# A change to a kernel

A Trainium2 kernel in raw Bass. Each change is traced through the code before it is run; then its result is given, and at the end why.

## The inputs

From the reference program:

~~~python
D_MODEL = 1024
BATCH = 1
SEQ = 512
DEPTH = 2
N_MIXERS = 2
HEAD_DIM_A = 64
DIL_GROUPS = ((128, 1), (512, 4), (2048, 16))
HEADS_PER_GROUP_A = 6
N_HEADS_A = HEADS_PER_GROUP_A * len(DIL_GROUPS)
WIDTH_A = N_HEADS_A * HEAD_DIM_A
N_BUCKETS = 32
T5_MAX_DISTANCE = 1024
N_HEADS_B = 16
QK_NOPE_DIM = 64
QK_ROPE_DIM = 32
V_HEAD_DIM = 64
Q_LORA_RANK = 256
KV_LORA_RANK = 128
WIDTH_B = N_HEADS_B * V_HEAD_DIM
IN_B = Q_LORA_RANK + KV_LORA_RANK + QK_ROPE_DIM + WIDTH_B
ROPE_THETA = 10000.0
Q_BLOCK = 128
DEPTH_A = (DEPTH + N_MIXERS - 1) // N_MIXERS
DEPTH_B = DEPTH // N_MIXERS
DEEPNORM_ALPHA = (2.0 * DEPTH) ** 0.25
DEEPNORM_BETA = (8.0 * DEPTH) ** -0.25
LN_EPS = 1e-5
RMS_EPS = 1e-6
NEG_INF = -1e30
N_META = 16
D_RNN = D_MODEL
LRU_HEADS = 16
LRU_HEAD_DIM = D_RNN // LRU_HEADS
CONV_A = 4
LRU_C = 8.0
D_CONV = D_MODEL
CONV_B = 3
N_GROUPS = 4
EXPERTS_PER_GROUP = 8
N_EXPERTS = N_GROUPS * EXPERTS_PER_GROUP
TOP_K = 2
D_EXPERT = D_MODEL // 2
BLK = 128
def setup_inputs(seed=0):
    out = dict(first_inputs(seed))
    for name, value in second_inputs(seed + 1).items():
        if name != "x":
            out[name + "_2"] = value
    return out
def setup_inputs(seed=0):
    import zlib
    import numpy as np
    out = dict(_drawn_inputs(seed))
    spreads = {}
    factors = {'c': 2.848,
     'rel_bias': 8.0,
     'ada_b': 8.0,
     'a_w_in': 4.845,
     'a_w_out': 6.33,
     'b_w_in': 2.958,
     'b_q_norm': 8.0,
     'b_w_uq': 8.0,
     'b_kv_norm': 8.0,
     'b_w_out': 2.967,
     'lru_conv_b_2': 3.353,
     'lru_b_a_2': 41.419,
     'lru_b_i_2': 21.352,
     'moe_b_group_2': 5.532,
     'moe_b_expert_2': 17.858}
    for name, (base, spread) in spreads.items():
        noise = np.random.default_rng([zlib.crc32(name.encode()), seed]).standard_normal(out[name].shape)
        drawn = base * np.exp(spread * noise) if base else spread * noise
        out[name] = __import__('jax').numpy.asarray(drawn.astype(out[name].dtype))
    for name, factor in factors.items():
        out[name] = (out[name] * factor).astype(out[name].dtype)
    return out
~~~

## The kernel

This version passes the check below. Parts that the changes do not touch are left out, as marked.

~~~python
from collections import deque
from contextlib import ExitStack
import numpy as np
import concourse.bass as bass
from concourse import mybir
F32 = mybir.dt.float32
BF16 = mybir.dt.bfloat16
I32 = mybir.dt.int32
U32 = mybir.dt.uint32
ALU = mybir.AluOpType
ACT = mybir.ActivationFunctionType
AX = mybir.AxisListType
# ... lines 13 to 20 left out
HPG = 6
HD = 64
WA = GROUPS * HPG * HD
GW = HPG * HD
GC = GW // P
NB = 32
# ... lines 27 to 55 left out
def bucket(rel):
    half, exact = NB // 2, NB // 4
# ... lines 58 to 61 left out
def constants():
    d = 255 - np.arange(2 * 256)
    sel = np.zeros((NB + 1, GROUPS, 512), np.float32)
    for g, dil in enumerate(DILS):
# ... lines 66 to 70 left out
        for i in range(512):
            sel[bucket(rel[i]) if ok[i] else NB, g, i] = 1.0
    heads = np.zeros((HPG, GC, P), np.float32)
# ... lines 74 to 78 left out
    cos, sin = np.cos(ang).T, np.sin(ang).T
    rot = np.stack([np.concatenate([cos, cos]), np.concatenate([-sin, sin])], axis=1).astype(np.float32)
    return {"bucket_sel": sel, "head_sel": heads, "rotary": np.tile(rot, (4, 1, 1))}
FIRST_MODS = (0, 2, 1, 3)
LATE_MODS = [(0, 4), (0, 5)] + [(1, s) for s in range(6)]
MOD_AT = (3, 7, 11, 15, 27, 28, 29, 30)
def expert_stream(l):
    out = [("expert", l, (e, w)) for e in range(FIXED) for w in range(2)] + [("expert", l, (e, 2)) for e in range(FIXED)]
    for e in range(FIXED, NE):
        out += [("expert", l, (e, w)) for w in range(2)] + [("expert", l, (e - 1, 2))] * (e > FIXED)
    return out + [("expert", l, (NE - 1, 2))]
def plan_slabs():
    out = [("ada", 0, s) for s in FIRST_MODS]
    for g in range(GROUPS):
        out += [("win_a", 0, (t, g)) for t in range(3)]
        if g == 1:
            out += [("ada", l, s) for l, s in LATE_MODS[:4]]
        if g == 2:
            out += [("ada", l, s) for l, s in LATE_MODS[4:]]
    out += [("win_a", 0, (3, g)) for g in range(GROUPS)]
    out += [("wout_a", 0, s) for s in range(3)]
    out += [("win_b", 0, s) for s in range(3)] + [("ukv", 0, 0), ("uq", 0, 0)]
    out += [("wout_b", 0, s) for s in range(2)]
    out += [("lru_in", 0, s) for s in (0, 2, 1, 3)] + [("lru_out", 0, s) for s in range(2)]
    out += expert_stream(0)
    out += [("sc_in", 0, (t, h)) for h in range(2) for t in (1, 2, 0)] + [("sc_out", 0, s) for s in range(2)]
    out += expert_stream(1)
    return out
STREAM = plan_slabs()
TURN = {k: n for n, k in enumerate(STREAM)}
def place_slabs():
    slot, use, prev, last, ring_at = [], [], [], {}, 0
    for n, (kind, l, at_) in enumerate(STREAM):
        if kind == "expert":
            if n == TURN[("expert", l, (0, 0))]:
                cycle = deque([(ring_at + j) % RING for j in range(RING)] + list(range(RING, SLABS)))
            if cycle[0] == LENT and l == 0 and at_[0] > LAST_LENT:
                cycle.popleft()
            s = cycle[0]
            cycle.rotate(-1)
        else:
            s, ring_at = ring_at, (ring_at + 1) % RING
        slot.append(s)
        prev.append(last.get(s))
        use.append(1 if prev[-1] is None else use[prev[-1]] + 1)
        last[s] = n
    return slot, use, prev
SLOT, USE, PREV = place_slabs()
PROWS = {}
_at = 0
for _n, _k in (("c", 8), ("ada_b", 48), ("qn", 2), ("kvn", 1), ("conv_w", 32), ("conv_b", 8), ("b_a", 8),
               ("b_i", 8), ("lam", 8)):
    PROWS[_n] = _at
    _at += _k
NROWS = _at
SC0 = P
LN0 = SC0 + 24
LNROWS = 80
HEAVY_AT = tuple(range(FIXED, FIXED + 4 * HEAVY, 4))
def expert_ranks():
    light = iter(range(HEAVY, NE - FIXED))
    return [NE - FIXED + s if s < FIXED else HEAVY_AT.index(s) if s in HEAVY_AT else next(light) for s in range(NE)]
RANK = expert_ranks()
def expert_blocks():
    return [(s, RANK[s] + min(RANK[s], HEAVY) + i) for s in range(NE) for i in range(1 + (RANK[s] < HEAVY))]
BLOCKS = expert_blocks()
assert [c for _, c in BLOCKS] == [NBS - FIXED + i for i in range(FIXED)] + [c for g in range(HEAVY) for c in (
    2 * g, 2 * g + 1, *range(2 * HEAVY + 3 * g, 2 * HEAVY + 3 * g + 3))] + list(range(5 * HEAVY, NBS - FIXED))
LENT_BACK = sum(s <= LAST_LENT for s, _ in BLOCKS)
BLOCKS_TO = [sum(s <= t for s, _ in BLOCKS) for t in range(NE)]
assert len(BLOCKS) == NBS and sorted(c for _, c in BLOCKS) == list(range(NBS))
def routers_after(order, hold):
    after = [[order[i - 1]] if i else [] for i in range(len(order))]
    if hold:
        after[1:4] = [], [order[0]], [order[1], order[2]]
    return after
def with_router(out, l, order, hold=False):
    j = []
    for t, done_ in zip(order, routers_after(order, hold)):
        j += [f"{out}_{t}"] + [f"router{l}_{s}" for s in done_]
# ... lines 159 to 166 stand in the diff
    j += [f"fac_{c}" for c in range(9)]
    j += [f"outA_{t}" for t in range(NT)]
    j += [f"lat_{c}" for c in range(3)] + ["kr4", "rms0", "rms1", "lat_3"] + ["gateb1", "sgB_0", "sgB_1"] + [f"vB_{t}" for t in range(NT)]
    j += ["qr_0", "kn_0", "qn_0", "kn_2", "qn_2"]
    j += [f"sgB_{c}" for c in range(2, DC)]
    for h in range(4, HB, 2):
        j += [f"qr_{h}"] * (h % 4 == 0) + [f"kn_{h}", f"qn_{h}"]
    j += [f"outB_{t}" for t in range(NT)]
    for c in range(DC):
        j += [f"uy_{c}", f"ux_{c}"] * (c < WHOLE_LRU) + ([f"ra_{c - 1}", f"ri_{c - 1}"] if c else [])
    j += ["ra_7", "ri_7"]
    j += ["metaC"] + with_router("outC", 0, ORDER_C, hold=True)
    j += ["cg_0", "cv_0"]
    j += with_router("outD", 1, (0, 1, 2, 3))
    return j
# ... lines 182 to 188 stand in the diff
for _i in range(7):
    FILL_A.setdefault(32 + _i * 4 // 7, []).append(f"sgA_{_i}")
for _g in range(2):
    FILL_A[33 + _g] += [f"negmax{_g}", f"den{_g}"]
SEVEN = 7
WHOLE_LRU = 2
LRU_PAIRS = DC - WHOLE_LRU
LRU_DONE, LRU_READ = SEVEN * LRU_PAIRS, 6 * LRU_PAIRS
SC_PAIRS = [p for c in range(DC) for p in [("conv", c)] * (c > 0) + [("gate", c - 1)] * (c % 2)]
SC_PAIR = {p: i for i, p in enumerate(SC_PAIRS)}
JOBS = plan_jobs()
JOB = {n: i for i, n in enumerate(JOBS)}
assert len(JOB) == len(JOBS)
OUT = {n: i for i, n in enumerate(n for n in JOBS if n[:3] == "out")}
UNITS_A = [(0, 2 * c + i, n) for c in range(GC) for n in range(NT) for i in range(2)] + \
    [(g, h, None) for g in (1, 2) for h in range(HPG)]
NUA = len(UNITS_A)
NUB = HB * NT
def unit_b(u):
    return 2 * (u // 8) + u % 2, u % 8 // 2
def pair_ahead(u, at):
    return 2 * (u // 8 + 1) if u >= 8 and u // 8 < HB // 2 - 1 and u % 8 == at else None
def build(nc, a, out):
    with ExitStack() as ctx:
        def sb(name, shape, dt=F32):
            return ctx.enter_context(nc.sbuf_tensor(name, shape, dt))
        def sem(name):
            return ctx.enter_context(nc.semaphore(name))
        ring = sb("ring", [P, RING * SLAB])
        arena = sb("arena", [P, 25600])
        lnp = sb("lnp", [P, 2, D])
        gate_b = arena[:, 5120:6144]
        ident = sb("ident", [P, P])
        ones = sb("ones", [P, P])
        before = sb("before", [P, P], BF16)
        ones_h = sb("ones_h", [P, P], BF16)
        cols = sb("cols", [P, LN0 + LNROWS])
        csilu = sb("csilu", [P, 2, DC])
        fold1 = csilu
        mod = sb("mod", [P, 2, 24])
        lamc = sb("lamc", [P, 4, DC])
        half_b = sb("half_b", [P, 2, DC])
        spec = sb("spec", [P, 64])
        eps_col = spec[:, 63:64]
        expert_of = arena[:, 25552:25584]
        group_of = sb("group_of", [P, NE])
        negm = sb("negm", [P, GROUPS, NT, HPG])
        den = arena[:, 25472:25472 + GROUPS * NT * HPG].rearrange("p (g t h) -> p g t h", g=GROUPS, t=NT)
        nmax = sb("nmax", [P, 8])
        dsum = sb("dsum", [P, 8])
        slot_tok = arena[:, 24784:24784 + NBLK].bitcast(I32)
        half_id = arena[:, 24848:24848 + NBLK].bitcast(I32)
        pair_tok = arena[:, 24904:24904 + NPR].bitcast(I32)
        row_cols = arena[:, 24924:24924 + 4 * DC].rearrange("p (l i c) -> p l i c", l=2, i=2)
        key_bias = sb("key_bias", [P, NE])
        upper = sb("upper", [P, 1])
        empty_row = negm[0:1].rearrange("p g t h -> p (g t h)")[:, 0:NBLK]
        order_i = mod[0:NE].rearrange("p l n -> p (l n)")[:, 0:1].bitcast(I32)
        over_i = sb("over_i", [1, NOVER + 1], I32)
        gates = arena[:, 25584:25594].rearrange("p (k t) -> p k t", k=2)
        ps = ctx.enter_context(nc.psum_tensor("ps", [P, 8, 512], F32))
        def at(o, n):
            return arena[:, o:o + n]
        X = at(0, 5 * D).rearrange("p (t d) -> p t d", d=D)
        HT = at(6144, DC * TM).rearrange("p (c t) -> p c t", t=TM)
        R0 = 10368
        M0 = R0 + 1920
        qkv_at = [0, R0 + 4608]
        oT_a = at(R0, 9 * S).rearrange("p (c t) -> p c t", t=S)
        bias0 = at(R0 + 9216, HPG * 384).rearrange("p (h j) -> p h j", j=384)
        bias12 = [at(R0 + 11520 + 768 * g, HPG * P).rearrange("p (h j) -> p h j", j=P) for g in range(2)]
        scores_sb = [at(R0 + 13056 + 512 * i, 512) for i in range(3)]
        pt_a = [at(4608, 512), at(R0 + 14592, 512), lnp[:, 1, 0:512], lnp[:, 1, 512:D]]
        x_first = at(qkv_at[1], NT * D).rearrange("p (t d) -> p t d", d=D)
        q_g = [at(qkv_at[g % 2], GC * S).rearrange("p (c t) -> p c t", t=S) for g in range(GROUPS)]
        k_g = [at(qkv_at[g % 2] + 1536, GC * S).rearrange("p (c t) -> p c t", t=S) for g in range(GROUPS)]
        v_g = [at(qkv_at[g % 2] + 3072, NT * GW).rearrange("p (t f) -> p t f", f=GW) for g in range(GROUPS)]
        sg_a = at(qkv_at[1], 9 * S).rearrange("p (c t) -> p c t", t=S)
        rows_m = at(R0 + 9216, 3 * S).rearrange("p (g t) -> p g t", t=S)
        rows_d = at(R0 + 10752, 3 * S).rearrange("p (g t) -> p g t", t=S)
# ... lines 269 to 353 left out
        bsel = at(R0 + 1792, 1536).rearrange("p (g i) -> p g i", g=3)
        relb = at(R0 + 3328, 18)
        hsel = lnp[0:HPG, 0, 0:GC * P].rearrange("p (c f) -> p c f", f=P)
# ... lines 357 to 362 left out
        bvec = dram("bias_vectors", [HPG, 3, 512])
# ... lines 364 to 439 left out
        def taken(eng, name):
            eng.wait_ge(proj_free[JOB[name] % 2], JOB[name] // 2 + 1)
# ... lines 442 to 485 left out
        def consumed(turn):
# ... lines 487 to 494 left out
            last = {
                "ada": lambda: f"mod{l}_{s}",
                "win_a": lambda: f"qkv{s[1]}_{(2, 5, 9)[s[0]]}" if s[0] < 3 else f"sgA_{3 * s[1] + 2}",
# ... lines 498 to 646 left out
        def _(pe):
            count = [0]
            def begin(name, ahead=0):
                n = count[0] + ahead
                assert JOBS[n] == name, (JOBS[n], name)
                if n >= 2:
                    pe.wait_ge(proj_free[n % 2], n // 2)
                return ps[:, 2 * (n % 2), :], ps[:, 2 * (n % 2) + 1, :]
            def end(ins):
                ins.then_inc(proj_done, 1)
                count[0] += 1
            def product(dst, pairs):
                for i, (w, m) in enumerate(pairs):
                    ins = pe.matmul(dst, w, m, start=i == 0, stop=i == len(pairs) - 1)
                return ins
# ... lines 662 to 689 left out
                        for s in after[i]:
                            router(s)
                    if hold and i == 2:
                        turn_tile(k, order[1])
                if early:
                    start_early(early, k)
                turn_tile(k, order[-1])
                if router:
                    router(order[-1])
            def router(l):
                def tile(t):
                    n = TURNED[((3, 5)[l], t)]
                    for h in range(2):
                        pe.wait_ge(turn_copied[h], n + 1)
                    pe.wait_ge(rw_in, 16 * 8)
                    b0, _ = begin(f"router{l}_{t}")
                    end(product(b0[0:rows_of(t), 0:36], [(HT[:, k, tokens(t)], rw[:, l, k, :]) for k in range(DC)]))
                return tile
            started = {}
            SPLIT = META + 3 * P
            def chunk(banks, w, cols_, moving, m, lo, hi):
                for b, (s0, s1) in [(banks[0], moving)] if isinstance(moving[0], int) else zip(banks, moving):
                    c0, c1 = max(s0, lo), min(s1, hi)
                    if c0 < c1:
                        ins = product(b[0:m, c0 - s0:c1 - s0], [(w[:, k, cols_], HT[:, k, c0:c1]) for k in range(DC)])
                return ins
            def start_early(jobs, k, t=2, lo=0, hi=SPLIT):
                for h in range(2):
                    pe.wait_ge(turn_copied[h], TURNED[(k, t)] + 1)
                for i, (name, turn, w, cols_, moving) in enumerate(jobs):
                    if lo == 0:
                        landed(pe, turn)
                        started[name] = begin(name, i)
                    chunk(started[name], w, cols_, moving, P, lo, hi)
            def feature_major(name, w, cols_, moving, m=P):
                lo = SPLIT if name in started else 0
                banks = started.pop(name) if name in started else begin(name)
                end(chunk(banks, w, cols_, moving, m, lo, TM))
            WHOLE = (META, TM)
            BOTH = ((0, TM // 2), (TM // 2, TM))
            def out_products(b, h, tile, y, parts, ks):
                r = rows_of(tile)
                for k in ks:
                    w, kk = parts[k]
                    ins = pe.matmul(b[0:r, :], y(k), w[:, kk, 512 * h:512 * h + 512], start=k == 0, stop=k == len(parts) - 1)
                return ins
            def start_out(name, ahead, tile, y, parts, made=None):
                started[name] = begin(name, ahead)
                for k in range(len(parts) - 1):
                    if made:
                        pe.wait_ge(made, k + 1)
                    for h, b in enumerate(started[name]):
                        out_products(b, h, tile, y, parts, (k,))
            def token_major(name, tile, y, parts, middle=None):
                n = len(parts)
                ks = range(n - 1 if name in started else 0, n)
                b0, b1 = started.pop(name) if name in started else begin(name)
                out_products(b0, 0, tile, y, parts, ks).then_inc(half_out, 1)
                if middle:
                    out_products(b1, 1, tile, y, parts, ks[:4])
                    middle()
                    ks = ks[4:]
                end(out_products(b1, 1, tile, y, parts, ks))
            def modulation(l, s):
                acc = slab(TURN[("ada", l, s)])[:, 0:512]
                pe.wait_ge(mod_sum, 6 * l + s + 1)
                b0, _ = begin(f"mod{l}_{s}")
                for m in range(4):
                    ins = pe.matmul(b0[:, m:m + 1], acc[:, P * m:P * (m + 1)], ones[:, 0:1], start=True, stop=True)
                end(ins)
            def gate_rows(l):
                pe.wait_ge(diag_ready, l + 1)
                b0, b1 = begin(f"gateb{l}")
                product(b0, [(ones[:], gate_b[:, 0:512])])
                end(product(b1, [(ones[:], gate_b[:, 512:1024])]))
            pe.wait_ge(pool_set, 3)
            pe.wait_ge(prow_in, 16 * 9)
            b0, _ = begin("params")
            end(pe.transpose(b0[:, 0:NROWS], prow[0:NROWS, :], ident[0:NROWS, 0:NROWS]))
            def tables():
# ... lines 770 to 780 stand in the diff
                if i == 0:
                    pe.wait_ge(csilu_ready, 1)
                landed(pe, turn)
                b0, b1 = begin(name, ahead)
                for k in range(DC):
                    h = k % 2
                    ins = pe.matmul(b0[64 * h:64 * h + 64, :], csilu[:, 1, k:k + 1].to_broadcast([P, 64]), w[:, k, :],
                                    start=k < 2, stop=k >= DC - 2)
                ins.then_inc(mod_row, 1)
                return b1
            def mod_columns(i, b1):
                pe.wait_ge(mod_sum, i + 1)
                for m in range(4):
                    ins = pe.matmul(b1[:, 2 * m:2 * m + 2], mod_rows[i][:, P * m:P * (m + 1)], ident[:, 0:P:64], start=True, stop=True)
                end(ins)
            into = mod_product(0, 0)
            for i in range(1, 4):
                then = mod_product(i, 1)
                mod_columns(i - 1, into)
                into = then
            for t, h in FIRST_TURNS[:2]:
                first_turn(t, h)
            mod_columns(3, into)
            for t, h in FIRST_TURNS[2:]:
                first_turn(t, h)
            def first_queries():
                turn = TURN[("win_a", 0, (0, 0))]
                landed(pe, turn)
                w = shaped(turn, DC, GW)
                banks = [begin("qkv0_0")[0], begin("qkv0_1", 1)[0]]
                for half in range(2):
                    pe.wait_ge(first_act, 2 * half + 2)
                    pe.wait_ge(first_vec, 2 * half + 2)
                    for c in range(2):
                        for k in range(4 * half, 4 * half + 4):
                            ins = pe.matmul(banks[c], w[:, k, P * c:P * (c + 1)], HT[:, k, META:TM], start=k == 0, stop=k == DC - 1)
                        if half:
                            end(ins)
            def qkv(g, i):
                t = 0 if i < 3 else 1 if i < 6 else 2
                turn = TURN[("win_a", 0, (t, g))]
                landed(pe, turn)
                w = shaped(turn, DC, GW)
                if t < 2:
                    c = i - 3 * t
                    feature_major(f"qkv{g}_{i}", w, slice(P * c, P * (c + 1)), WHOLE)
                else:
                    n = i - 6
                    b0, _ = begin(f"qkv{g}_{i}")
                    lhs = [(HT[:, k, META + P * n:META + P * (n + 1)] if g == 0 else
                            HT[:, k, META + n:TM:4]) for k in range(DC)]
                    end(product(b0[:, 0:GW], [(lhs[k], w[:, k, :]) for k in range(DC)]))
            def sg_a_job(c):
                turn = TURN[("win_a", 0, (3, c // 3))]
                landed(pe, turn)
                feature_major(f"sgA_{c}", shaped(turn, DC, GW), slice(P * (c % 3), P * (c % 3 + 1)), WHOLE)
            def rows_job(name):
                g = int(name[-1])
                pe.wait_ge(probs_ready, (24, 30, 36)[g])
                b0, _ = begin(name)
                for n in range(NT):
                    ins = pe.transpose(b0[0:HPG, P * n:P * (n + 1)], (negm if name[0] == "n" else den)[:, g, n, :], ident[:])
                end(ins)
            def scores_a(u):
                g, h, n = UNITS_A[u]
                if h == 0 and (n or 0) == 0:
                    taken(pe, f"qkv{g}_8")
                    taken(pe, f"qkv{g}_9")
                if u >= 2:
                    pe.wait_ge(scores_read, u)
                c = h // 2
                for n in (n,) if g == 0 else range(NT):
                    t = slice(P * n, P * (n + 1))
                    k0, k1 = (max(0, n - 1), min(NT, n + 2)) if g == 0 else (n, n + 1)
                    o = 0 if g == 0 else P * n
                    for i in range(2):
                        q, k = (x[g][64 * i:64 * i + 64, c, :] for x in (q_g, k_g))
                        ins = pe.matmul(ps[:, 4 + i, o:o + P * (k1 - k0)], q[:, t], k[:, P * k0:P * k1], start=True, stop=True)
                        if g == 0 or n == NT - 1:
                            ins.then_inc(scores_ready, 1)
            def width_a(u):
                g, _, n = UNITS_A[u]
                return 512 if g else P * (min(NT, n + 2) - max(0, n - 1))
            def turn_probs(u, sp, width):
                pe.wait_ge(probs_ready, u + 1)
                if u >= 2:
                    pe.wait_ge(pt_copied, u - 1)
                b = ps[:, (6, 1)[u % 2], :]
                for i in range(width // P):
                    ins = pe.transpose(b[:, P * i:P * (i + 1)], sp[u % 3][:, P * i:P * (i + 1)], ident[:])
                ins.then_inc(pt_ready, 1)
            def pv_a(u):
                g, h, n = UNITS_A[u]
                pe.wait_ge(pt_copied, u + 2)
                pair = 3 * g + h // 2
                if (n or 0) == 0 and pair >= 2:
                    pe.wait_ge(o_copied, pair - 1)
                o = ps[:, (7, 3)[pair % 2], :]
                if g == 0:
                    k0, k1 = max(0, n - 1), min(NT, n + 2)
                    terms = [(P * n, k, P * (k - k0), k == k0, k == k1 - 1) for k in range(k0, k1)]
                else:
                    terms = [(P * k, k, P * k, True, True) for k in range(NT)]
                for q, k, p, first, last in terms:
                    for i in range(2):
                        ins = pe.matmul(o[64 * i:64 * i + 64, q:q + P], v_g[g][:, k, HD * (h + i):HD * (h + i + 1)],
                                        pt_a[(u + i) % 4][:, p:p + P], start=first, stop=last)
                        if k == terms[-1][1]:
                            ins.then_inc(pv_done, 1)
            first_queries()
# ... lines 891 to 896 stand in the diff
                for name in FILL_A.get(u, []):
                    if name[:3] == "qkv":
                        qkv(int(name[3]), int(name[5:]))
                    elif name[:3] == "mod":
                        modulation(int(name[3]), int(name[5:]))
                    elif name == "gateb0":
                        gate_rows(0)
                    elif name[:-1] in ("negmax", "den"):
                        rows_job(name)
                    else:
                        sg_a_job(int(name[4:]))
                if 1 <= u <= NUA:
                    turn_probs(u - 1, scores_sb, width_a(u - 1))
                if u >= 3 and u % 2:
                    pv_a(u - 3)
            rows_job("negmax2")
            rows_job("den2")
            sg_a_job(7)
            sg_a_job(8)
            pe.wait_ge(factors_ready, 1)
            for c in range(9):
                b0, _ = begin(f"fac_{c}")
                end(product(b0, [(hsel[:, c % 3, :], rows_m[0:HPG, c // 3, :])]))
            turns = [TURN[("wout_a", 0, s)] for s in range(3)]
            for t in turns:
                landed(pe, t)
            parts = [(shaped(turns[k // 4], 4 if k < 8 else 1, D), k % 4) for k in range(9)]
            taken(pe, "fac_7")
            taken(pe, "fac_8")
            pe.wait_ge(pt_copied, NUA)
            pe.wait_ge(o_copied, 9)
            t0 = TURN[("win_b", 0, 0)]
            w = shaped(t0, DC, 416)
            out_and_turn(1, range(NT), lambda t, middle: token_major(f"outA_{t}", t, lambda k: oT_a[:, k, P * t:P * (t + 1)], parts, middle),
                         early=[(f"lat_{c}", t0, w, slice(P * c, P * (c + 1)), WHOLE) for c in range(2)])
            ht_wait(pe, 1)
            for c in range(3):
                feature_major(f"lat_{c}", w, slice(P * c, P * c + P), WHOLE)
            b0, _ = begin("kr4")
            for k in range(DC):
                i = ROPE * (k % 4)
                ins = pe.matmul(b0[i:i + ROPE, :], w[:, k, 3 * P:3 * P + ROPE], HT[:, k, META:TM], start=k < 4, stop=k >= 4)
            end(ins)
            pe.wait_ge(lat_sq, 3)
            b0, _ = begin("rms0")
            end(product(b0, [(ones[:], sgB[:, 0, :]), (ones[:], sgB[:, 1, :])]))
            b0, _ = begin("rms1")
            end(product(b0, [(ones[:], sgB[:, 2, :])]))
            pe.wait_ge(fold4_set, 1)
            taken(pe, "kr4")
            b0, _ = begin("lat_3")
            end(product(b0[0:ROPE, :], [(fold4, kr_parts)]))
            gate_rows(1)
            def sg_b_job(c):
                turn = TURN[("win_b", 0, 1 + c // 4)]
                landed(pe, turn)
                feature_major(f"sgB_{c}", shaped(turn, DC, 512), slice(P * (c % 4), P * (c % 4 + 1)), WHOLE)
            for c in range(2):
                sg_b_job(c)
            tkv, tq_ = TURN[("ukv", 0, 0)], TURN[("uq", 0, 0)]
            landed(pe, tkv)
            landed(pe, tq_)
            wkv = slab(tkv)[:, 0:2048]
            wv = wkv.rearrange("p (h x f) -> p h x f", h=HB, x=2)
            wq = shaped(tq_, 2, HB * QW)
            pe.wait_ge(lat_ready, 3)
            for t in range(NT):
                b0, b1 = begin(f"vB_{t}")
                for h, b in enumerate((b0, b1)):
                    ins = pe.matmul(b, latB[:, 2, P * t:P * (t + 1)], wv[:, 8 * h:8 * h + 8, 1, :], start=True, stop=True)
                end(ins)
            def q_parts(name, h, heads, lo, hi):
                b0, _ = begin(name)
                n = hi - lo
                for k in range(2):
                    for i in range(heads):
                        w = wq[:, k, QW * (h + i) + lo:QW * (h + i) + hi]
                        ins = pe.matmul(b0[n * i:n * i + n, :], w, latB[:, k, :], start=k == 0, stop=k == 1)
                end(ins)
            def keys(h):
                if h % 4 == 0:
                    q_parts(f"qr_{h}", h, 4, NOPE, QW)
                b0, _ = begin(f"kn_{h}")
                for i in range(2):
                    ins = pe.matmul(b0[64 * i:64 * i + 64, :], wv[:, h + i, 0, :], latB[:, 2, :], start=True, stop=True)
                end(ins)
# ... lines 983 to 1046 left out
            def lru_gates(c):
                pe.wait_ge(bd_in[c % 2], 16 * 4 * (c // 2 + 1))
                pe.wait_ge(xc_ready, c + 1)
                for i, name in enumerate(("ra", "ri")):
                    b0, b1 = begin(f"{name}_{c}")
                    for h, b in enumerate((b0, b1)):
                        ins = pe.matmul(b[:, 0:264], wa_bd[:, c % 2, i, :], xcs[c % 2][:, 264 * h:264 * h + 264], start=True, stop=True)
                    end(ins)
# ... lines 1055 to 1063 left out
            def lru_products(j):
# ... lines 1065 to 1067 left out
                for i, (w, m, summed) in enumerate(((a11, b11, 0), (a12, b21, 0), (s2, t2, 2), (s1, t1, 1),
# ... lines 1069 to 1083 left out
                    product(lru_bank(j, i), [(w[:, k, :], m[:, k, :]) for k in range(4)]).then_inc(lru_done, 1)
# ... lines 1085 to 1093 left out
            meta_banks = begin("metaC")
# ... lines 1095 to 1100 left out
            def meta_out():
                taken(pe, "metaC")
                pe.wait_ge(fold_meta_set, 1)
                b0, b1 = begin("outC_4")
                pe.matmul(b0[0:META, :], fold_meta, meta_parts[:, 0:512], start=True, stop=True).then_inc(half_out, 1)
                end(pe.matmul(b1[0:META, :], fold_meta, meta_parts[:, 512:D], start=True, stop=True))
# ... lines 1107 to 1111 left out
            end(meta_part(DC - 1))
# ... lines 1113 to 1115 left out
            def route(l):
                tiles = range(5 if l == 0 else 4)
                pe.wait_ge(onehot_ready, l + 1)
                b0, _ = begin(f"ranks{l}")
                for t in tiles:
                    product(b0[:, NE * t:NE * (t + 1)], [(before[:], ohb[:, t, :])] + [(ones_h[:], ohb[:, s, :]) for s in range(t)])
                end(product(b0[:, 160:192], [(ones_h[:], ohb[:, s, :]) for s in tiles]))
                pe.wait_ge(above_ready, l + 1)
                b0, _ = begin(f"order{l}")
                end(product(b0[:, 0:NE], [(ones_h[0:NE, :], above[0:NE, :])]))
                b0, _ = begin(f"table{l}")
# ... lines 1127 to 1133 left out
                end(ins)
# ... lines 1135 to 1246 left out
            def seven_products(j):
# ... lines 1248 to 1250 left out
                for i, (w, m, summed) in enumerate(((a11, b11, 0), (a12, b21, 0), (s2, t2, 2), (s1, t1, 1), (s4, b22, 0),
# ... lines 1252 to 1268 left out
                    product(seven_bank(j, i), [(w[:, k, :], m[:, k, :]) for k in range(4)]).then_inc(seven_done, 1)
# ... lines 1270 to 1317 left out
        def _(act):
# ... lines 1319 to 1327 left out
            taken(act, "params")
# ... lines 1329 to 1337 left out
            act.dma_start(bsel[0:NB + 1, :, :], a["bucket_sel"]).then_inc(consts_in, 16)
            act.dma_start(hsel, a["head_sel"]).then_inc(consts_in, 16)
            act.dma_start(relb[0:NB, :], a["rel_bias"]).then_inc(consts_in, 16)
# ... lines 1341 to 1404 left out
            for h in range(2):
                taken(act, f"mod0_{h}")
                taken(act, f"mod0_{h + 2}")
                for t in (0, 2):
                    first_turn_copy(t, h)
            def qkv_out(g, i):
                name = f"qkv{g}_{i}"
# ... lines 1412 to 1433 left out
            for u in range(NUA + 1):
# ... lines 1435 to 1450 left out
                for name in FILL_A.get(u, []):
                    if name[:3] == "qkv":
# ... lines 1453 to 1460 left out
            act.activation(at(R0 + 9216, 3 * S)[0:HPG, :], at(R0 + 9216, 3 * S)[0:HPG, :], ACT.Exp).then_inc(fac_exp, 1)
# ... lines 1462 to 1658 left out
        def _(vec):
# ... lines 1660 to 1670 left out
            done(vec, "params")
            free(vec.tensor_copy(cols[:, 0:NROWS], job_bank("params", NROWS)), "params")
            taken(vec, "params")
# ... lines 1674 to 1714 left out
            def finish_and_turn(k, order, finish, logits=None, choose=None, hold=False):
                after, pending = routers_after(order, hold), []
                for i, t in enumerate(order):
# ... lines 1718 to 1723 left out
                    if late and i < len(order) - 1:
                        pending.append(late[0])
                        logits(late.pop(0))
                    normalise(k - 1, t)
                    for s in late:
                        logits(s)
                        pending.append(s)
# ... lines 1731 to 1785 left out
            def mod_copy(i):
                vec.wait_ge(mod_row, i + 1)
                vec.tensor_copy(mod_rows[i], job_bank(f"mod0_{FIRST_MODS[i]}")).then_inc(mod_sum, 1)
            def mod_columns(i):
                s = FIRST_MODS[i]
                name, o = f"mod0_{s}", PROWS["ada_b"] + 4 * s
# ... lines 1792 to 1819 left out
            done(vec, "taps")
            free(vec.tensor_copy(cols[:, SC0:LN0 + LNROWS], job_bank("taps", 24 + LNROWS)), "taps")
            for g in range(3):
                done(vec, f"toep{g}")
                free(vec.tensor_copy(brow[0:HPG, g, :], job_bank(f"toep{g}")[0:HPG, :]), f"toep{g}")
# ... lines 1825 to 1855 left out
            def rows_copy(name):
                g = int(name[-1])
                done(vec, name)
                src, d = job_bank(name)[0:HPG, :], (rows_m if name[0] == "n" else rows_d)[0:HPG, g, :]
# ... lines 1860 to 1868 left out
            for u in range(NUA + 2):
# ... lines 1870 to 1875 left out
                for name in FILL_A.get(u, []):
# ... lines 1877 to 1901 left out
            m_, d_, t_, s_ = rows_m[0:HPG], rows_d[0:HPG], rows_t[0:HPG, :], rows_s[0:HPG, :]
# ... lines 1903 to 2083 left out
            def lru_sums(j, steps):
# ... lines 2085 to 2088 left out
                table = ((c11, u, 1), (u, u, 2), (v, u, 3), (u, u, 4), (c22, u, 3), (c21, u, 5), (c12, v, 6))
                for i in steps:
                    to, x, n = table[i]
# ... lines 2092 to 2146 left out
            def route(l):
# ... lines 2148 to 2208 left out
                name = f"table{l}"
# ... lines 2210 to 2414 left out
        def _(pool):
# ... lines 2416 to 2431 left out
            pool.memset(relb[NB:NB + 1, :], NEG).then_inc(prow_set, 1)
# ... lines 2433 to 2446 left out
            landed(pool, TURN[("ada", 0, FIRST_MODS[-1])])
            pool.dma_start(bvec, brow[0:HPG, :, :]).then_inc(bvec_out, 16)
            pool.wait_ge(bvec_out, 16)
            pool.dma_start(bias0, bass.AP(bvec.tensor, 0, [[1, P], [1536, HPG], [1, 384]])).then_inc(toep_in, 16)
            for g in (1, 2):
                pool.dma_start(bias12[g - 1], bass.AP(bvec.tensor, 512 * g + P, [[1, P], [1536, HPG], [1, P]])).then_inc(toep_in, 16)
# ... lines 2453 to 2644 left out
~~~

## The check

Each version is built for the chip and then run in the instruction-level simulator with its race detector on. The run must end, and the outputs must be finite and agree with the reference within bounds. A version can fail by a data race, a semaphore race, a deadlock, NaN or inf, wrong values, a read of memory that it has not written, or a refusal by the build. The simulator fills memory that was never written with NaN and refuses most reads of bytes that still belong to an earlier tile.

## Change 1, to the kernel above

~~~diff
--- before.py
+++ after.py
@@ -159,8 +159,9 @@
     return j + [f"router{l}_{order[-1]}", f"ranks{l}", f"order{l}", f"table{l}"]
 ORDER_C = (0, 4, 1, 2, 3)
 def plan_jobs():
-    j = ["params"] + [f"mod0_{s}" for s in FIRST_MODS] + ["qkv0_0", "qkv0_1", "taps"] + [f"toep{g}" for g in range(3)]
-    j += [f"qkv0_{i}" for i in range(2, 10)]
+    j = ["params"] + [f"mod0_{s}" for s in FIRST_MODS] + ["qkv0_0", "qkv0_1", "taps"]
+    for i in range(2, 10):
+        j += [f"qkv0_{i}"] + [f"toep{i - 2}"] * (i < 5)
     for u in range(36):
         j += FILL_A.get(u, [])
     j += ["negmax2", "den2", "sgA_7", "sgA_8"]
@@ -182,7 +183,7 @@
 FILL_A = {}
 for _i in range(10):
     FILL_A.setdefault(2 + 2 * _i, []).append(f"qkv1_{_i}")
-    FILL_A.setdefault(26 + _i * 4 // 10, []).append(f"qkv2_{_i}")
+    FILL_A.setdefault((26, 26, 27, 28, 28, 29, 30, 30, 31, 31)[_i], []).append(f"qkv2_{_i}")
 for _i, (_l, _s) in enumerate(LATE_MODS):
     FILL_A.setdefault(MOD_AT[_i], []).append(f"mod{_l}_{_s}")
 FILL_A[25] = ["gateb0"]
@@ -770,11 +771,11 @@
                 pe.wait_ge(prow2_in, 16 * 5)
                 b0, _ = begin("taps")
                 end(pe.transpose(b0[:, 0:24 + LNROWS], prow2[0:24 + LNROWS, :], ident[0:24 + LNROWS, 0:24 + LNROWS]))
+            def table(g):
                 pe.wait_ge(consts_in, 48)
                 pe.wait_ge(prow_set, 1)
-                for g in range(3):
-                    b0, _ = begin(f"toep{g}")
-                    end(product(b0[0:HPG, :], [(relb[0:NB + 1, HPG * g:HPG * (g + 1)], bsel[0:NB + 1, g, :])]))
+                b0, _ = begin(f"toep{g}")
+                end(product(b0[0:HPG, :], [(relb[0:NB + 1, HPG * g:HPG * (g + 1)], bsel[0:NB + 1, g, :])]))
             def mod_product(i, ahead):
                 name, turn = f"mod0_{FIRST_MODS[i]}", TURN[("ada", 0, FIRST_MODS[i])]
                 w = shaped(turn, DC, 512)
@@ -891,6 +892,8 @@
             tables()
             for i in range(2, 10):
                 qkv(0, i)
+                if i < 5:
+                    table(i - 2)
             for u in range(NUA + 2):
                 if u < NUA and u % 2 == 0:
                     scores_a(u)
~~~

### Trace

1. Hunks in diff order.
 - `plan_jobs`: the three `toep` jobs leave their run after `taps` and alternate with `qkv0_2..4`. This touches job numbers, the job bank pair (PSUM banks 0/1 or 2/3 by parity) and `proj_free`.
 - `FILL_A`: `qkv2_0..9` move from units 26..29 to 26..31.
 - `tables()` loses its loop and its two waits; the new `table(g)` carries them.
 - The PE body calls `table(i - 2)` after `qkv(0, i)` for i = 2, 3, 4.

2. Job numbering at the head of the list. `params` is 0, the mods 1 to 4, `qkv0_0` 5, `qkv0_1` 6, `taps` 7.
 - Before: `toep0..2` were 8, 9, 10 and `qkv0_2..9` were 11 to 18.
 - After: `qkv0_2` 8, `toep0` 9, `qkv0_3` 10, `toep1` 11, `qkv0_4` 12, `toep2` 13, `qkv0_5` 14, up to `qkv0_9` 18.
 The PE calls qkv(0,2), table(0), qkv(0,3), table(1), qkv(0,4), table(2), qkv(0,5), which agrees with `assert JOBS[n] == name`. From `qkv0_5` to `qkv0_9` the numbers are unchanged.

3. Do the moved table products keep their waits? `table(g)` has both `pe.wait_ge(consts_in, 48)` and `pe.wait_ge(prow_set, 1)`. These cover the three constant loads (16 each) and the memset of `relb[NB:NB + 1, :]`. Repeating them three times is harmless: the counts are reached and the waits do not clear them. `bsel` lies at 10368 + 1792 = 12160 to 13696 and `relb` at 13696 to 13714. The group 0 outputs `q_g[0]`, `k_g[0]`, `v_g[0]` occupy 0 to 4608. Interleaving therefore does not let those outputs land on the table operands.

4. Can the Vector side stall on the new order? It runs `done(vec, "taps")`, then copies and frees each `toep{g}`. The name lookup goes through `JOB`, so the bank follows the new number. `qkv0_3` (job 10) needs job 8, `qkv0_2`, freed. Which engine frees each group 0 projection stands in left-out lines, though `qkv_out` is defined on the Scalar engine. If Vector freed `qkv0_2` only after its `toep` loop, there would be a cycle here too, but the printed lines do not settle it.

5. Slab release: `consumed` names `qkv{g}_2`, `qkv{g}_5`, `qkv{g}_9` for a group's three slabs. Within each group the relative order is unchanged. The `ada` slabs of `LATE_MODS[4:]` come after the group 2 slabs in `STREAM`, and `mod` jobs were already mixed with `qkv2` jobs before. The mod entries stay at 27, 28, 29, 30. The loading code is left out; no finding follows from this.

6. The second hunk by units. Old expression 26 + i*4//10 for i = 0..9: 26, 26, 26, 27, 27, 28, 28, 28, 29, 29. New tuple: 26, 26, 27, 28, 28, 29, 30, 30, 31, 31. So `qkv2_6` and `qkv2_7` go to unit 30, and `qkv2_8` and `qkv2_9` to unit 31. `plan_jobs` walks `FILL_A` for u in range(36), and the PE walks the same dictionary, so the names still agree and no assertion trips in `begin`.

7. When is group 2 first read? `GW` = 6 * 64 = 384, so `GC` = 3; with `NT` = 4, `UNITS_A` has 3 * 4 * 2 = 24 group 0 units, 0 to 23. Group 1 with h = 0..5 takes 24 to 29, and group 2 takes 30 to 35. `UNITS_A[30]` is (2, 0, None).

8. The PE loop at each u runs `if u < NUA and u % 2 == 0:` / `scores_a(u)` first, and only then `for name in FILL_A.get(u, []):`.
 - u = 0: `scores_a(0)` waits for `qkv0_8` and `qkv0_9`, jobs 17 and 18, already issued. It passes.
 - u = 24: `scores_a(24)` waits for `qkv1_8` and `qkv1_9`, issued at units 18 and 20. It passes.
 - u = 30: h = 0 and `(n or 0) == 0`, so the PE executes `taken(pe, "qkv2_8")` and `taken(pe, "qkv2_9")`.

9. Can those waits be met? `taken` is `eng.wait_ge(proj_free[JOB[name] % 2], JOB[name] // 2 + 1)`. The count for one parity rises by one per freed job: `begin` for job n waits for n // 2, which is exactly the number of earlier jobs of that parity. Reaching JOB // 2 + 1 requires that `qkv2_8` itself has been computed and freed. The PE is the only engine that makes it, and issues it in `FILL_A[31]`, after both the wait at u = 30 and the fill of u = 30 in its own instruction stream.

10. Could reordering or another increment rescue it? `end(ins)` raises `proj_done` only after the job's matmuls, and a consumer starts on that. The Trainium skill's TensorE page limits PE reordering to pulling LDWEIGHTS ahead; matmuls stay in program order. The wait also sits before the needed matmuls in the same stream, and nothing printed raises `proj_free` without a job. Jobs of units up to 29 can free at most `qkv2_5` and the `mod` at 29; even `qkv2_6` and `qkv2_7` are unissued. The PE stops for ever.

11. Old schedule as a control: `qkv2_9` sat at unit 29, issued one trip before `scores_a(30)`, so the wait was satisfiable. The deciding fact is that the fill at u follows the scores at u, so the last legal unit is 29.

12. Weighing. The head reorder looks sound as far as it is printed, with an unseen consumer order for `qkv0_2..4`. The move of `qkv2_6..9` to units 30 and 31 gives a self-wait on the PE at u = 30, certain on every schedule. Vector and Scalar then wait for jobs and scores that never come. The forecast is a deadlock, with no wrong data needed to meet it.

Verdict before the run: it deadlocks (chance of passing: 2 in 100).

### Result

The version deadlocked.

~~~text
DeadlockException: Deadlock detected!
simulate(): machine quiescent with 15 timeline(s) still parked — deadlock:
  Core 0: DVE waits for PE, PE waits for ACT, ACT waits for DVE.
  The program has branches, so an instruction said to be still to come may never run.
  Core 0: DVE is stuck at I-15655 (EventSemaphore, just before kernel.py:1845): scores_ready (Sem144) is 30 and must be >= 31. PE I-2943 (Matmult, kernel.py:859) would add 1, but comes 7 instructions after I-2936, where PE is stuck; 69 more instructions would add to it.
  Core 0: PE is stuck at I-2936 (EventSemaphore, just before kernel.py:859): proj_free0 (Sem110) is 22 and must be >= 24. ACT I-12771 (Activation, kernel.py:1425) would add 1, but comes 5 instructions after I-12764, where ACT is stuck; 61 more instructions would add to it.
  Core 0: ACT is st
~~~

## Trying a fix

Step 9 found this. In the message, PE waits on `proj_free0` for 24 and sees 22: `qkv2_8` is job 46, so `taken` asks for 46 // 2 + 1, while even jobs through 42 were freed. DVE's `scores_ready` 31 follows. The ACT line is cut off.

~~~diff
--- before.py
+++ after.py
@@ -184,5 +184,5 @@
 for _i in range(10):
     FILL_A.setdefault(2 + 2 * _i, []).append(f"qkv1_{_i}")
-    FILL_A.setdefault((26, 26, 27, 28, 28, 29, 30, 30, 31, 31)[_i], []).append(f"qkv2_{_i}")
+    FILL_A.setdefault((26, 26, 27, 27, 28, 28, 28, 29, 29, 29)[_i], []).append(f"qkv2_{_i}")
 for _i, (_l, _s) in enumerate(LATE_MODS):
     FILL_A.setdefault(MOD_AT[_i], []).append(f"mod{_l}_{_s}")
~~~

All ten group 2 projections are now issued by unit 29, before `scores_a(30)` waits; `qkv2_8` and `qkv2_9` become jobs 44 and 45. No projection comes earlier than in the passing schedule, and no unit gets more than three. The table interleaving stays, and the run went past it. The mods at 27 and 28 follow fewer projections than before, so a left-out slab or race condition is the remaining risk, a small one. Chance of passing: 91 in 100.

The patched version passed the check.

The run confirms that the table interleaving and the new tuple pass together; neither was tried alone, and the patched version was not run on a chip. The patch cures the fault by issuing the needed jobs before the wait, with no order added. It gives up units 30 and 31: against the first kernel only `qkv2_2`, `qkv2_4` and `qkv2_7` still move, each one unit later. The forecast's risk in left-out slab or race conditions did not show.

## Why change 1 failed

The rule, from the code: the engine that makes a job, here the PE, may not wait for that job to be freed before its own stream has issued it. In the first kernel the `taken` lines in `scores_a` were protected only by the schedule, whose `qkv2` jobs ended at unit 29. A chip would hang likewise (not run); the Trainium skill's page "Debugging Trainium Hangs" lists unsatisfiable semaphore waits as a cause.

The trace in hindsight. The forecast before the first run was right. Steps 8 and 9 decided it, and they hold. Step 4's doubt, the consumer order for `qkv0_2..4`, rested on left-out lines; the failing run reached unit 30 and the patched version keeps that order and passes, so it is closed for the simulator. Step 5's unseen slab loading is closed in the same way for the patched schedule. Step 12 says that Vector and Scalar wait for jobs and scores; the message confirms this for DVE, while it reports ACT as waiting for DVE. The trace named no second fault, and none showed.

To carry over. When projection jobs are moved later in a per-unit schedule, compare the new unit with the first unit whose code waits for them, and check whether that wait comes before or after the fill in the same trip.
